# A change to a kernel

A Trainium2 kernel in raw Bass. Each change is traced through the code before it is run; then its result is given, and at the end why.

## The inputs

From the reference program:

~~~python
D_MODEL = 1024
BATCH = 1
SEQ = 512
DEPTH = 1
CHUNK = 64
D_MIX = D_MODEL
SSD_HEADS = 8
SSD_HEAD_DIM = 64
SSD_INNER = SSD_HEADS * SSD_HEAD_DIM
SSD_GROUPS = 2
SSD_STATE = 128
CONV_WIDTH = 4
SSD_CONV_DIM = SSD_INNER + 2 * SSD_GROUPS * SSD_STATE
ATT_HEADS = 8
ATT_HEAD_DIM = 64
ATT_INNER = ATT_HEADS * ATT_HEAD_DIM
Q_BLOCK = 128
N_EXPERT_GROUPS = 4
EXPERTS_PER_GROUP = 4
N_EXPERTS = N_EXPERT_GROUPS * EXPERTS_PER_GROUP
TOP_K = 2
D_FF_EXPERT = 512
DEEPNORM_ALPHA = (2.0 * DEPTH) ** 0.25
DEEPNORM_BETA = (8.0 * DEPTH) ** -0.25
LN_EPS = 1e-5
RMS_EPS = 1e-5
IN_SIZES = (SSD_INNER, SSD_CONV_DIM, SSD_HEADS, ATT_INNER, ATT_INNER, ATT_INNER, ATT_HEADS)
D_IN_PROJ = SSD_INNER + SSD_CONV_DIM + SSD_HEADS + 3 * ATT_INNER + ATT_HEADS
DEPTH_2 = 2
N_MIXERS = 2
N_ATTN_LAYERS = (DEPTH_2 + 1) // 2
N_RWKV_LAYERS = DEPTH_2 // 2
DA_HEADS = 8
DA_HEAD_DIM = D_MODEL // (2 * DA_HEADS)
DA_QBLOCK = 128
RW_HEAD = 64
RW_HEADS = D_MODEL // RW_HEAD
RW_GN_EPS = 64e-5
def setup_inputs(seed=0):
    out = dict(first_inputs(seed))
    for name, value in second_inputs(seed + 1).items():
        if name != "x":
            out[name + "_2"] = value
    return out
def setup_inputs(seed=0):
    import zlib
    import numpy as np
    out = dict(_drawn_inputs(seed))
    spreads = {}
    factors = {'conv_b': 3.993,
     'router_group_b': 5.462,
     'router_expert_b': 5.397,
     'attn_subln_g_2': 6.278,
     'rw_w1_2': 8.0,
     'rw_w2_2': 8.0,
     'rw_a0_2': 5.613,
     'rw_k_k_2': 8.0,
     'rw_k_a_2': 8.0,
     'rw_lnx_g_2': 22.646,
     'rw_lnx_b_2': 23.475,
     'moe_rg_b_2': 6.131,
     'moe_re_b_2': 6.286}
    for name, (base, spread) in spreads.items():
        noise = np.random.default_rng([zlib.crc32(name.encode()), seed]).standard_normal(out[name].shape)
        drawn = base * np.exp(spread * noise) if base else spread * noise
        out[name] = __import__('jax').numpy.asarray(drawn.astype(out[name].dtype))
    for name, factor in factors.items():
        out[name] = (out[name] * factor).astype(out[name].dtype)
    return out
~~~

## The kernel

This version passes the check below. Parts that the changes do not touch are left out, as marked.

~~~python
from contextlib import ExitStack
import numpy as np
import concourse.bass as bass
from concourse import mybir
F32 = mybir.dt.float32
I32 = mybir.dt.int32
U32 = mybir.dt.uint32
ALU = mybir.AluOpType
ACT = mybir.ActivationFunctionType
AX = mybir.AxisListType.X
P = 128
T = 512
D = 1024
NT = T // P
NK = D // P
CH = 512
# ... lines 17 to 21 left out
HEADS = 8
# ... lines 23 to 30 left out
SCALE = HD ** -0.5
# ... lines 32 to 40 left out
        self.sem = sem
        self.total = 0
    def take(self, n):
        base = self.total
        self.total += n
        return base
class Chain:
    def __init__(self, eng, steps):
        self.eng, self.steps = eng, steps
    def __call__(self, ins):
        self.steps.total += 1
        ins.then_inc(self.steps.sem, 1)
        self.eng.wait_ge(self.steps.sem, self.steps.total)
def build(nc, a, out, stop=None):
    ctx = ExitStack()
    with ctx:
        def sb(name, cols, dt=F32):
            return ctx.enter_context(nc.sbuf_tensor(name, [P, cols], dt))
        def signal(name):
            return Signal(ctx.enter_context(nc.semaphore(name)))
        ring = sb("ring", SLOTS * NK * CH)
        x_tok = sb("x_tok", NT * D)[:, :].rearrange("p (j d) -> p j d", j=NT)
        xt_mem = sb("xt_mem", NK * T)
        xT = xt_mem[:, :].rearrange("p (k t) -> p k t", k=NK)
# ... lines 65 to 67 left out
        small = sb("small", 760)
        ps = ctx.enter_context(nc.psum_tensor("ps", [P, 8, 512], F32))
# ... lines 70 to 72 left out
        ident, mask_qk, mask_sq, before, ones, low_ts, low_st, upto_st = (const(n) for n in range(8))
        iota_f = cst[:, 8 * P:8 * P + BLK]
        cols = cst[:, 8 * P + BLK:8 * P + BLK + 64]
        eps_ln = cols[:, 0:1]
        one_col = cols[:, 1:2]
        eps_gn = cols[:, 2:3]
        def view(mem, at, *shape):
            n = int(np.prod(shape))
            v = mem[:, at:at + n]
            if len(shape) == 2:
                return v.rearrange("p (a b) -> p a b", a=shape[0])
            if len(shape) == 3:
                return v.rearrange("p (a b c) -> p a b c", a=shape[0], b=shape[1])
            return v
        def slot(n):
            return ring[:, n * NK * CH:(n + 1) * NK * CH]
        arrived = [signal(f"chunk_arrived{n}") for n in range(SLOTS)]
        arrived_x = [signal(f"third_expert_{kind}_arrived") for kind in ("gate", "up", "down")]
        loaded = signal("params_loaded")
        x_loaded = signal("x_loaded")
        zeroed = signal("ybuf_zeroed")
        consts = signal("consts_ready")
        mm = signal("matmuls_done")
        tr = signal("transposes_done")
        ev = signal("act_evacuated")
        dv = signal("dve_evacuated")
# ... lines 99 to 105 stand in the diff
        pe_a = signal("pe_a_done")
        pe_b = signal("pe_b_done")
        pe_c = signal("pe_c_done")
        act_a = signal("act_a_done")
        act_b = signal("act_b_done")
        dve_a = signal("dve_a_done")
        dve_b = signal("dve_b_done")
        dve_c = signal("dve_c_done")
        def cols_of(w, c0):
            return w.rearrange("(k p) n -> p k n", p=P)[:, :, c0:c0 + CH]
# ... lines 116 to 123 left out
        for n, ws in enumerate((
                [(w_in, (O_Z, O_XS, O_BC, O_Q, O_K, O_V)), (w_out, (0, CH))],
                [(w_qkv, range(0, 3 * D, CH)), (w_o2, (0, CH))],
                [(rkv[0], (0, CH)), (rkv[1], (0, CH)), (rkv[2], (0, CH)), (w_o3, (0, CH))])):
# ... lines 128 to 133 left out
        def load_chunk(eng, n):
            eng.dma_start(chunk_dst(stream[n], n), stream[n]).then_inc(arrived[n % SLOTS].sem, 16)
        def wait_chunk(eng, n):
            eng.wait_ge(arrived[n % SLOTS].sem, 16 * (n // SLOTS + 1))
        gu = a["moe_w_gu_2"]
        gate_src = [a["w_gate"][0], gu[0][:, :, 0:CH], gu[1][:, :, 0:CH]]
        up_src = [a["w_up"][0], gu[0][:, :, CH:D], gu[1][:, :, CH:D]]
# ... lines 141 to 145 left out
        def load_expert_chunk(eng, l, e, j, n):
            src = expert_src(l, e, kinds(n - j)[j])
            eng.dma_start(chunk_dst(src, n), src).then_inc(arrived[n % SLOTS].sem, 16)
        used = {}
        def stream_mixer(sp, first, last):
            for n in range(first, last):
                if n - SLOTS in used:
                    sp.wait_ge(*used[n - SLOTS])
                if stream[n] is not None:
                    load_chunk(sp, n)
                else:
                    l = max(i for i in range(3) if moe_at[i] <= n)
                    load_expert_chunk(sp, l, (n - moe_at[l]) // 3, (n - moe_at[l]) % 3, n)
        def transpose_stage(src, dst):
            t0 = tr.take(NK)
            with nc.Block() as block:
                @block.tensor
                def _(pe):
                    for k in range(NK):
                        for j in range(NT):
                            ins = pe.transpose(ps[:, k, j * P:(j + 1) * P], src(j, k), ident)
                        ins.then_inc(tr.sem, 1)
                @block.scalar
                def _(act):
                    for k in range(0, NK, 2):
                        act.wait_ge(tr.sem, t0 + k + 1)
                        act.activation(dst[:, k, :], ps[:, k, :], ACT.Copy)
                @block.vector
                def _(dve):
# ... lines 175 to 204 stand in the diff
                @block.sync
                def _(sp):
                    stream_mixer(sp, first + SLOTS, first + SLOTS + 2)
# ... lines 208 to 213 stand in the diff
                        for c in range(2):
                            if j == 0:
                                wait_chunk(pe, first + c)
                            w = slot((first + c) % SLOTS).rearrange("p (k n) -> p k n", k=NK)
                            for k in range(NK):
# ... lines 219 to 231 stand in the diff
                            ins = dve.scalar_tensor_tensor(xc, xc, alpha, ps[:, 2 * j + c, :],
                                                           ALU.mult, ALU.add)
# ... lines 234 to 241 stand in the diff
            zeroed.take(16)
            with nc.Block() as block:
                @block.sync
                def _(sp):
                    sp.dma_start(x_tok, a["x"][0].rearrange("(j p) d -> p j d", p=P)).then_inc(x_loaded.sem, 16)
                    stream_mixer(sp, 0, SLOTS)
                    sp.wait_ge(x_loaded.sem, l0 + 16)
                @block.scalar
                def _(act):
                    act.wait_ge(consts.sem, z0 + 1)
                    act.dma_start(ybuf.rearrange("(r p) d -> p r d", p=P),
                                  zeros.unsqueeze(1).to_broadcast([P, ybuf.shape[0] // P, D])).then_inc(zeroed.sem, 16)
                @block.gpsimd
                def _(pool):
# ... lines 256 to 260 left out
                    for m, v in ((ident, 0.0), (mask_qk, 0.0), (mask_sq, 0.0), (before, 1.0), (ones, 1.0),
                                 (low_ts, 1.0), (low_st, 1.0), (upto_st, 1.0)):
                        pool.memset(m, v)
                    pool.memset(eps_ln, LN_EPS)
# ... lines 265 to 268 left out
                    select(ident, 1.0, ALU.not_equal, 0, -1, 1)
# ... lines 270 to 288 left out
        def in_proj_stage():
# ... lines 290 to 296 left out
            l0, c0, m0, e0, z0 = loaded.take(16 * 13), consts.take(1), mm.take(25), ev.take(25), dve_a.take(32)
            first = mixer_at[0]
            for c in range(6):
                used[first + c] = (mm.sem, m0 + 1 + 4 * (c + 1))
            with nc.Block() as block:
                @block.sync
                def _(sp):
                    stream_mixer(sp, first + SLOTS, first + 12)
                @block.gpsimd
                def _(pool):
# ... lines 307 to 312 left out
                    def load(dst, src):
                        pool.dma_start(dst, src).then_inc(loaded.sem, 16)
# ... lines 315 to 327 left out
                    pool.wait_ge(loaded.sem, l0 + 16 * 13)
# ... lines 329 to 332 left out
                def _(pe):
                    pe.wait_ge(loaded.sem, l0 + 16 * 13)
                    for n in range(25):
# ... lines 336 to 338 left out
                        if n == 0:
# ... lines 340 to 342 left out
                            ins.then_inc(mm.sem, 1)
# ... lines 344 to 357 left out
                        ins.then_inc(mm.sem, 1)
                @block.scalar
                def _(act):
                    act.wait_ge(consts.sem, c0 + 1)
                    for n in range(25):
                        act.wait_ge(mm.sem, m0 + n + 1)
# ... lines 364 to 381 left out
                def _(dve):
                    dve.wait_ge(consts.sem, c0 + 1)
                    dve.wait_ge(mm.sem, m0 + 1)
# ... lines 385 to 403 left out
        CB_AT = (0, 512, 896, 1152)
# ... lines 405 to 413 left out
        def decay_stage():
            tmp = xt_mem[0:64, 3072:3584]
            l0, a0, d0 = loaded.take(32), act_a.take(6), dve_a.take(1)
# ... lines 417 to 419 left out
                def _(pool):
                    with nc.allow_non_contiguous_dma("one value per partition"):
                        pool.dma_start(coef[0:HEADS, :], a["a_log"][0].unsqueeze(1)).then_inc(loaded.sem, 16)
                    pool.dma_start(dskip, a["d_skip"][0].partition_broadcast(P)).then_inc(loaded.sem, 16)
                    pool.wait_ge(loaded.sem, l0 + 32)
                @block.scalar
                def _(act):
                    link = Chain(act, act_chain)
                    act.wait_ge(loaded.sem, l0 + 32)
                    act.activation(coef[0:HEADS, :], coef[0:HEADS, :], ACT.Exp).then_inc(act_a.sem, 1)
                    link(act.activation(tmp, gate_u, ACT.Abs))
                    link(act.activation(tmp, tmp, ACT.Exp, scale=-1.0))
                    act.activation(tmp, tmp, ACT.Ln, bias=one_col[0:64, :]).then_inc(act_a.sem, 1)
                    for j in range(NT):
                        act.wait_ge(tr.sem, t0 + j + 1)
                        act.activation(xs_tok[:, j, :], ps[:, j, :], ACT.Copy).then_inc(act_a.sem, 1)
# ... lines 436 to 484 left out
        def ssd_stage():
            eb = [view(xt_mem, 2 * TRI, TRI), view(arena, 4128 + 2048, TRI)]
            gnorm = rows[:, 2 * T:3 * T]
            l0 = loaded.take(16)
            m0, e0, g0 = pe_a.take(4 * HEADS), act_a.take(4 * HEADS + 2), dve_a.take(4 * HEADS)
            y0, d0 = pe_b.take(HEADS), dve_b.take(HEADS)
            k0 = dve_c.take(2)
            with nc.Block() as block:
                @block.gpsimd
                def _(pool):
                    pool.dma_start(gnorm, a["ssd_norm_g"][0].partition_broadcast(P)).then_inc(loaded.sem, 16)
                @block.tensor
                def _(pe):
# ... lines 498 to 510 left out
                    for h in range(HEADS):
# ... lines 512 to 516 left out
                        for j in range(NT):
                            for i in range(j + 1):
                                at = CB_AT[i] + (j - i) * P
# ... lines 520 to 523 left out
                def _(act):
                    for h in range(HEADS):
                        if h >= 2:
                            act.wait_ge(pe_b.sem, y0 + h - 1)
                        for i in range(NT):
                            w = T - i * P
                            act.wait_ge(pe_a.sem, m0 + 4 * h + i + 1)
                            act.activation(eb[h % 2][:, CB_AT[i]:CB_AT[i] + w], ps[:, i, 0:w], ACT.Exp,
                                           bias=neg_c[:, i, h:h + 1]).then_inc(act_a.sem, 1)
# ... lines 533 to 574 left out
        def attention_stage(n_comp, q, k, v, dv_head, put, lam=None, forget=False):
            jobs = HEADS * NT
            prob = [[view(xt_mem, (2 * b + c) * T, T) for c in range(2)] for b in range(2)]
            turned = [view(xt_mem, (4 + b) * T, T) for b in range(2)]
            st = view(small, 696, 2, 8)
            m0, x0, e0, n0 = pe_a.take(jobs * n_comp), dve_a.take(jobs * n_comp), act_a.take(jobs * n_comp), dve_b.take(jobs)
            t0, c0, o0, d0 = tr.take(jobs), act_b.take(jobs), pe_b.take(jobs), dve_c.take(jobs)
# ... lines 582 to 585 left out
            with nc.Block() as block:
# ... lines 587 to 629 left out
                def _(act):
                    for s in range(jobs + 2):
                        if s < jobs:
                            for c in range(n_comp):
# ... lines 634 to 636 left out
                                act.activation(prob[s % 2][c][:, 0:width(s)], score(s, c), ACT.Exp,
                                               bias=st[:, s % 2, 2 + c:3 + c], scale=SCALE,
# ... lines 639 to 675 left out
        def moe_stage(l, alpha, g_src, b_src, last):
# ... lines 677 to 682 left out
            at = [400]
            def take(*shape, dt=F32):
                v = view(arena, at[0], *shape)
                at[0] += int(np.prod(shape))
                return v.bitcast(dt) if dt != F32 else v
# ... lines 688 to 713 left out
            l0, m0, d0, a0 = loaded.total, mm.take(2), dve_a.take(3), act_a.take(2)
# ... lines 715 to 721 left out
            with nc.Block() as block:
# ... lines 723 to 740 left out
                def _(pe):
                    pe.wait_ge(loaded.sem, l0 + 16 * (n_w + 2))
                    for j in range(NT):
                        pe.matmul(ps[:, j, 0:NR], ones[0:1, :], brow, start=True, stop=False)
                        for k in range(NK):
                            ins = pe.matmul(ps[:, j, 0:NR], xT[:, k, j * P:(j + 1) * P], wr[:, k, :],
                                            start=False, stop=(k == NK - 1))
                    ins.then_inc(mm.sem, 1)
                    pe.wait_ge(dve_a.sem, d0 + 3)
                    for j in range(NT):
                        for i in range(j + 1):
                            pe.matmul(ps[:, 4, j * E:(j + 1) * E], before if i == j else ones, pick[:, i, :],
                                      start=(i == 0), stop=(i == j))
                    for i in range(NT):
                        ins = pe.matmul(ps[:, 5, 0:E], ones, pick[:, i, :], start=(i == 0), stop=(i == NT - 1))
                    ins.then_inc(mm.sem, 1)
                @block.scalar
                def _(act):
                    act.wait_ge(dve_a.sem, d0 + 1)
                    act.activation(expo, expo, ACT.Exp).then_inc(act_a.sem, 1)
                    act.wait_ge(dve_a.sem, d0 + 2)
                    act.activation(ratio, ratio, ACT.Exp).then_inc(act_a.sem, 1)
                @block.vector
                def _(dve):
# ... lines 765 to 772 left out
                    dve.wait_ge(mm.sem, m0 + 1)
# ... lines 774 to 776 left out
                    dve.tensor_tensor(expo, gl, bc(gmax, G), ALU.subtract).then_inc(dve_a.sem, 1)
# ... lines 778 to 784 left out
                    dve.tensor_tensor(ratio, m2, m1, ALU.subtract).then_inc(dve_a.sem, 1)
                    dve.tensor_tensor(pick, pick1, pick2, ALU.add).then_inc(dve_a.sem, 1)
                    dve.wait_ge(act_a.sem, a0 + 2)
# ... lines 788 to 792 left out
                    dve.wait_ge(mm.sem, m0 + 2)
# ... lines 794 to 813 left out
            s_hit, s_got, s_rows, s_turned, s_xg, s_gu, s_silu, s_h, s_hturned, s_hT, s_down, s_y, s_even, s_odd, s_slots = (
                signal(f"{n}{l}").sem for n in (
# ... lines 816 to 826 left out
            with nc.Block() as block:
                @block.sync
                def _(sp):
# ... lines 830 to 834 left out
                    def follow(i, q):
                        sp.wait_ge(s_down, value(sp, bass.ds(3 * i + q + 1, 1)))
# ... lines 837 to 847 left out
                    if l < 2:
                        for n in range(mixer_at[l + 1], mixer_at[l + 1] + SLOTS):
                            k = (n - SLOTS - c0) // 3
                            e = 3 * (k // 2) + k % 2
                            sp.wait_ge(s_down, value(sp, slice(e + 1, e + 2)))
                            load_chunk(sp, n)
                @block.tensor
                def _(pe):
# ... lines 856 to 870 left out
                    def expert(i, q):
# ... lines 872 to 884 left out
                        with pe.Fori(start, end) as g:
# ... lines 886 to 896 left out
                            pe.transpose(ps[:, 3, 0:P], hidden, ident).then_inc(s_hturned, 1)
# ... lines 898 to 900 left out
                            pe.wait_ge(s_y, g + 1)
                            for f in range(NT):
                                for q, at in enumerate(quarters):
                                    ins = pe.matmul(ps[at, 4, 0:W], hT[:, f * BLK:(f + 1) * BLK], wd[:, f, q * W:(q + 1) * W],
# ... lines 905 to 912 left out
                def _(act):
                    def take_rows():
                        act.activation(x_rows, ps[:, 0, 0:W].rearrange("p (h c) -> p h c", h=2), ACT.Copy).then_inc(s_rows, 1)
# ... lines 916 to 920 left out
                    with act.Fori(0, pairs) as p:
                        for b in range(2):
# ... lines 923 to 925 left out
                            act.wait_ge(s_got, g + 2)
                            take_rows()
                            act.wait_ge(s_y, g + 2)
# ... lines 929 to 935 stand in the diff
                        dve.tensor_tensor(hit1, mid(iota_f, NT), bc(slots_now[:, 0, :], BLK), ALU.is_equal)
                        dve.tensor_tensor(hit2, mid(iota_f, NT), bc(slots_now[:, 1, :], BLK), ALU.is_equal).then_inc(s_slots, 1)
                        dve.wait_ge(s_slots, g * 2 + 1)
                        dve.tensor_tensor(hit, hit1, hit2, ALU.add).then_inc(s_hit, 1)
                        dve.tensor_scalar(slots_now, slots_now, float(BLK), None, ALU.subtract).then_inc(s_slots, 1)
                        dve.wait_ge(s_slots, g * 2 + 2)
# ... lines 942 to 948 stand in the diff
                    with dve.Fori(0, pairs) as p:
                        for b in range(2):
# ... lines 951 to 959 left out
                            dve.wait_ge(s_down, g + 1)
                            dve.wait_ge(s_stored[b], p * 16 + 16)
# ... lines 962 to 968 stand in the diff
                    for j in range(NT):
# ... lines 970 to 992 stand in the diff
        o2 = view(arena, 3 * NK * T, NT, D)
        lam = cols[:, 8:9]
        lam_rows = rows[:, 0:256].rearrange("p (n d) -> p n d", n=4)
        subln = rows[:, 256:256 + P]
        def qkv_stage():
            first = mixer_at[1]
            m0, e0, l0 = mm.take(24), ev.take(24), loaded.take(32)
            for c in range(6):
                used[first + c] = (mm.sem, m0 + 4 * (c + 1))
            prods = view(rows, 512, 2, HD)
            sums = cols[:, 16:18]
            x0, a0 = dve_a.take(1), act_a.take(1)
            with nc.Block() as block:
                @block.sync
                def _(sp):
                    stream_mixer(sp, first + SLOTS, first + 12)
                @block.gpsimd
                def _(pool):
                    pool.dma_start(lam_rows, a["attn_lambda_2"][0].partition_broadcast(P)).then_inc(loaded.sem, 16)
                    pool.dma_start(subln, a["attn_subln_g_2"][0].partition_broadcast(P)).then_inc(loaded.sem, 16)
                @block.tensor
                def _(pe):
                    for n in range(24):
# ... lines 1016 to 1021 left out
                        for k in range(NK):
                            wj, xj = w[:, k, :], xT[:, k, :]
                            if c < 4:
                                wj = w[:, k, j * P:(j + 1) * P]
                            else:
                                xj = xT[:, k, j * P:(j + 1) * P]
                            lhs, rhs = (wj, xj) if c < 4 else (xj, wj)
                            ins = pe.matmul(ps[:, n % 8, :], lhs, rhs, start=(k == 0), stop=(k == NK - 1))
                        ins.then_inc(mm.sem, 1)
                @block.scalar
                def _(act):
                    act.wait_ge(dve_a.sem, x0 + 1)
                    act.activation(sums, sums, ACT.Exp).then_inc(act_a.sem, 1)
                    for n in range(24):
                        c, j = n // 4, n % 4
                        act.wait_ge(mm.sem, m0 + n + 1)
                        dst = (q2, k2)[c // 2][:, 4 * (c % 2) + j, :] if c < 4 else v2[:, j, (c - 4) * CH:(c - 3) * CH]
                        act.activation(dst, ps[:, n % 8, :], ACT.Copy).then_inc(ev.sem, 1)
                @block.vector
                def _(dve):
                    link = Chain(dve, dve_chain)
                    dve.wait_ge(loaded.sem, l0 + 32)
                    link(dve.tensor_tensor(prods, lam_rows[:, 0:4:2, :], lam_rows[:, 1:4:2, :], ALU.mult))
                    dve.tensor_reduce(sums, prods, AX, ALU.add).then_inc(dve_a.sem, 1)
                    dve.wait_ge(act_a.sem, a0 + 1)
                    link(dve.tensor_tensor(lam, sums[:, 0:1], sums[:, 1:2], ALU.subtract))
                    dve.tensor_scalar(lam, lam, LAMBDA_INIT, None, ALU.add)
        def subln_stage():
            squares = view(xt_mem, 0, NT, D)
            ms = cols[:, 16:48]
            x0, a0 = dve_a.take(1), act_a.take(1)
            heads = "p j (h d) -> p (j h) d"
            with nc.Block() as block:
                @block.scalar
                def _(act):
                    act.wait_ge(dve_a.sem, x0 + 1)
                    act.activation(ms, ms, ACT.Sqrt).then_inc(act_a.sem, 1)
                @block.vector
                def _(dve):
                    link = Chain(dve, dve_chain)
                    o = o2.rearrange(heads, h=DA_HEADS)
                    link(dve.tensor_tensor(squares, o2, o2, ALU.mult))
                    link(dve.tensor_reduce(ms, squares.rearrange(heads, h=DA_HEADS), AX, ALU.add))
                    dve.tensor_scalar(ms, ms, 1.0 / P, RMS_EPS, ALU.mult, ALU.add).then_inc(dve_a.sem, 1)
                    link(dve.tensor_scalar(subln, subln, 1.0 - LAMBDA_INIT, None, ALU.mult))
                    dve.wait_ge(act_a.sem, a0 + 1)
                    link(dve.reciprocal(ms, ms))
                    link(dve.tensor_tensor(o, o, ms.unsqueeze(2).to_broadcast([P, 32, P]), ALU.mult))
                    dve.tensor_tensor(o, o, subln.unsqueeze(1).to_broadcast([P, 32, P]), ALU.mult)
# ... lines 1071 to 1081 left out
        def rkv_stage():
# ... lines 1083 to 1092 left out
            m0, e0, l0 = mm.take(28), ev.take(28), loaded.take(16 * 16)
            x0, c0 = dve_a.take(6), consts.take(1)
            for c in range(6):
                used[first + c] = (mm.sem, m0 + 4 + 4 * (c + 1))
            with nc.Block() as block:
                @block.sync
                def _(sp):
                    stream_mixer(sp, first + SLOTS, first + 8)
                @block.gpsimd
                def _(pool):
                    def load(dst, src):
                        pool.dma_start(dst, src).then_inc(loaded.sem, 16)
# ... lines 1105 to 1120 left out
                def _(dve):
                    link = Chain(dve, dve_chain)
                    dve.tensor_tensor(xx[:, :, 1:T], xT[:, :, 0:T - 1], xT[:, :, 1:T], ALU.subtract)
                    link(dve.tensor_scalar(xx[:, :, 0:1], xT[:, :, 0:1], -1.0, None, ALU.mult))
                    dve.wait_ge(loaded.sem, l0 + 16 * 16)
                    for n, name in enumerate(mixes):
                        if name in "grk":
                            dve.wait_ge(mm.sem, m0 + {"g": 1, "r": 2, "k": 4}[name])
                        for k in range(NK):
                            ins = dve.scalar_tensor_tensor(buf[name][:, k, :], xx[:, k, :], mu[:, mixes[name], k:k + 1],
                                                           xT[:, k, :], ALU.mult, ALU.add)
                        ins.then_inc(dve_a.sem, 1)
                @block.tensor
                def _(pe):
                    pe.wait_ge(loaded.sem, l0 + 16 * 16)
                    order = list(mixes)
                    for n, job in enumerate(jobs):
# ... lines 1138 to 1141 left out
                        pe.wait_ge(dve_a.sem, x0 + order.index(name) + 1)
# ... lines 1143 to 1163 left out
                def _(act):
                    for n, job in enumerate(jobs):
                        act.wait_ge(mm.sem, m0 + n + 1)
                        bank = ps[:, n % 8, :]
                        if n < 4:
                            dst, src, f = ((h_wa[0:64, :], bank[0:64, :], ACT.Tanh), (h_wa[64:128, :], bank[64:128, :], ACT.Copy),
                                           (h_g, bank, ACT.Sigmoid), (h_g2, bank[0:GATE_LORA - P, :], ACT.Sigmoid))[n]
                        else:
                            name, c, j = job
                            src, f = bank, ACT.Copy
                            dst = v3[:, j, c * CH:(c + 1) * CH] if name == "v" else (rT if name == "r" else k3)[:, 4 * c + j, :]
                        act.activation(dst, src, f).then_inc(ev.sem, 1)
        def wkv_stage():
# ... lines 1177 to 1229 left out
            with nc.Block() as block:
# ... lines 1231 to 1258 left out
                def _(pe):
                    def lora(u):
# ... lines 1261 to 1269 left out
                    def turn(i, more):
# ... lines 1271 to 1293 left out
                        for r in range(ROUNDS):
# ... lines 1295 to 1305 left out
                            if more and r == 1:
                                pe.wait_ge(E["sq"], i + 2)
# ... lines 1308 to 1386 left out
                    pe.wait_ge(E["sq"], 1)
                    pe.wait_ge(E["lora"], 1)
# ... lines 1389 to 1395 left out
                def _(act):
                    def sigmoids(n):
                        act.wait_ge(E["lora"], n + 1)
                        act.wait_ge(E["par"], n + 1)
                        act.activation(logd, logd, ACT.Sigmoid, bias=pcol[:, W0:W0 + 1])
                        act.activation(lr, lr, ACT.Sigmoid, bias=pcol[:, A0:A0 + 1]).then_inc(E["sig"], 1)
                    def exponentials(n):
# ... lines 1403 to 1406 left out
                        act.wait_ge(E["ssq"], n + 1)
                        act.activation(heads, heads, ACT.Sqrt).then_inc(E["exp"], 1)
                    def turn(i, more):
                        act.wait_ge(E["turned"], i + 1)
# ... lines 1411 to 1414 left out
                        act.activation(k3[:, bass.ds(i, 1), 0:2 * NT], ps[:, 3, 0:2 * NT].unsqueeze(1), ACT.Copy).then_inc(E["tok"], 1)
                        act.wait_ge(E["yc"], i + 1)
                        act.activation(RQ.rearrange(tile4, j=NT), R_T, ACT.Copy)
                        for r in range(ROUNDS):
                            for u in range(8):
                                act.wait_ge(p_sq, i * 8 * ROUNDS + 8 * r + u + 1)
                                act.activation(XX[:, u, :], ps[:, u, 0:2 * P], ACT.Copy).then_inc(a_sq, 1)
# ... lines 1422 to 1430 left out
                        act.activation(Y0, ps[:, 4, :].rearrange("p (j e c) -> p j e c", j=NT, e=2), ACT.Copy).then_inc(E["y0c"], 1)
# ... lines 1432 to 1435 left out
                def _(dve):
# ... lines 1437 to 1444 left out
                    def squares(n, link):
# ... lines 1446 to 1448 left out
                        dve.tensor_tensor(norm, kk, kk, ALU.mult).then_inc(E["sq"], 1)
                    def log_decays(n, link):
# ... lines 1451 to 1453 left out
                        dve.tensor_tensor(before_d, cum, logd, ALU.subtract).then_inc(E["shift"], 1)
                        link(dve.tensor_scalar(K_T, lr, 1.0, pcol[:, K_A:K_A + 1], ALU.subtract, ALU.mult))
                        link(dve.scalar_tensor_tensor(K_T, K_T, 1.0, tile_of(k3, n), ALU.add, ALU.mult))
                    def inverse_norms(n, link):
                        dve.wait_ge(E["exp"], n + 1)
                        link(dve.tensor_scalar(heads, heads, 1e-12, None, ALU.max))
                        link(dve.reciprocal(heads, heads))
                        dve.tensor_copy(norm.rearrange("p (j e c) -> p j e c", j=NT, e=2),
                                        heads.unsqueeze(3).to_broadcast([P, NT, 2, HD])).then_inc(E["inverse"], 1)
                    def operands(n, link):
                        dve.scalar_tensor_tensor(A_T, kk.rearrange(tile4, j=NT), -1.0, before_d.rearrange(tile4, j=NT), ALU.mult, ALU.mult)
                        link(dve.tensor_tensor(B_T, kk, lr, ALU.mult))
                        dve.tensor_tensor(B_T, B_T, inv, ALU.mult)
# ... lines 1467 to 1473 stand in the diff
                        dve.wait_ge(E["low"], i + 1)
                        dve.tensor_tensor(XX[:, :, 0:P], ps[:, 4:6, :].rearrange("p b (u c) -> p (b u) c", u=4),
# ... lines 1476 to 1484 left out
                        for r in range(ROUNDS):
                            for u in range(8):
# ... lines 1487 to 1493 left out
                                    ins = unit_kk(u)
                                if r == 3:
# ... lines 1496 to 1510 stand in the diff
                            dve.wait_ge(E[done], 2 * i + 2)
                            dve.tensor_copy(dst[:, 4:8, :], ps[:, bank, :].rearrange("p (u c) -> p u c", u=4)).then_inc(E[taken], 1)
# ... lines 1513 to 1520 left out
                        for half in range(2):
                            dve.wait_ge(E["mn"], 2 * i + 1 + half)
                            for e in range(2):
                                dve.tensor_tensor(mt[rows_of(e), :, half, e * HD:(e + 1) * HD],
                                                  ps[rows_of(e), 5 + half, 0:NT * HD].rearrange("p (j i) -> p j i", j=NT),
                                                  ident[rows_of(e), rows_of(e)].unsqueeze(1).to_broadcast([HD, NT, HD]), ALU.add)
# ... lines 1527 to 1539 left out
                        for e in range(2):
                            for h in range(2):
                                ins = dve.tensor_tensor(tile_of(rT, i)[rows_of(h), :].rearrange("p (j e v) -> p j e v", j=NT, e=2)[:, :, e, :],
# ... lines 1543 to 1549 stand in the diff
                    dve.wait_ge(E["first_lora"], 1)
                    for u in range(8):
                        ins = take_lora(u)
                    ins.then_inc(E["lora"], 1)
                    log_decays(0, link)
                    dve.wait_ge(E["first_sums"], 1)
                    take_sums().then_inc(E["ssq"], 1)
# ... lines 1557 to 1562 left out
                    assert link.at == PREPARE_LINKS, link.at
                    turns(dve, turn)
            consts.take(1)
        def wkv_out_stage():
            y = arena[:, 0:NK * T].rearrange("p (n v) -> p n v", v=HD)
            by_tile = "p (c j v) -> p c j v"
            yc = arena[:, 0:NK * T].rearrange(by_tile, c=NK, j=NT)
# ... lines 1570 to 1574 left out
            l0, x0, a0, m0 = loaded.take(64), dve_a.take(1), act_a.take(1), mm.take(2 * NT)
            def by_channel(row):
                return row.rearrange("p (c v) -> p c v", c=NK).unsqueeze(2).to_broadcast([P, NK, NT, P])
            with nc.Block() as block:
                @block.sync
                def _(sp):
                    stream_mixer(sp, mixer_at[2] + 8, mixer_at[2] + 12)
                @block.gpsimd
                def _(pool):
                    for dst, src in ((g2a, a["rw_g2_2"][0][0:P]), (g2b[0:GATE_LORA - P, :], a["rw_g2_2"][0][P:GATE_LORA]),
                                     (ln_g, a["rw_lnx_g_2"][0].partition_broadcast(P)),
                                     (ln_b, a["rw_lnx_b_2"][0].partition_broadcast(P))):
                        pool.dma_start(dst, src).then_inc(loaded.sem, 16)
                @block.tensor
                def _(pe):
                    pe.wait_ge(loaded.sem, l0 + 64)
                    for n in range(2 * NT):
                        j, c = n // 2, n % 2
                        pe.matmul(ps[:, n, :], h_g[:, j * P:(j + 1) * P], g2a[:, c * CH:(c + 1) * CH], start=True, stop=False)
                        pe.matmul(ps[:, n, :], h_g2[:, j * P:(j + 1) * P], g2b[0:GATE_LORA - P, c * CH:(c + 1) * CH],
                                  start=False, stop=True).then_inc(mm.sem, 1)
                @block.scalar
                def _(act):
                    act.wait_ge(dve_a.sem, x0 + 1)
                    act.activation(var, var, ACT.Sqrt, bias=eps_gn).then_inc(act_a.sem, 1)
                @block.vector
                def _(dve):
# ... lines 1602 to 1615 left out
                    dve.wait_ge(act_a.sem, a0 + 1)
                    link(dve.reciprocal(var, var))
                    link(dve.tensor_tensor(y, y, var.unsqueeze(2).to_broadcast(wide), ALU.mult))
                    dve.wait_ge(loaded.sem, l0 + 64)
# ... lines 1620 to 1622 left out
                    for n in range(2 * NT):
                        j, c = n // 2, n % 2
                        dve.wait_ge(mm.sem, m0 + n + 1)
                        dve.tensor_tensor(yc[:, 4 * c:4 * c + 4, j, :], yc[:, 4 * c:4 * c + 4, j, :],
                                          ps[:, n, :].rearrange("p (c v) -> p c v", c=4), ALU.mult)
        def store_stage():
            o0 = stored.take(16)
            with nc.Block() as block:
                @block.sync
                def _(sp):
                    sp.dma_start(out[0].rearrange("(j p) d -> p j d", p=P), x_tok).then_inc(stored.sem, 16)
                    sp.wait_ge(stored.sem, o0 + 16)
        def program():
# ... lines 1636 to 1666 left out
            transpose_stage(lambda j, k: y3[:, k, j, :], mT3)
            project_out_stage(2, ALPHA_2, mT3, a["ln1_g_2"][1], a["ln1_b_2"][1])
            if stop == "h3":
# ... lines 1670 to 1676 stand in the diff
        "attn_subln_g_2", "rw_mu_2", "rw_w_rkv_2", "rw_w_o_2", "rw_w0_2", "rw_w1_2", "rw_w2_2", "rw_a0_2", "rw_a1_2",
        "rw_a2_2", "rw_g1_2", "rw_g2_2", "rw_k_k_2", "rw_k_a_2", "rw_r_k_2", "rw_lnx_g_2", "rw_lnx_b_2",
        "rw_v0_2", "rw_v1_2", "rw_v2_2",
# ... lines 1680 to 1697 left out
~~~

## The check

Each version is built for the chip and then run in the instruction-level simulator with its race detector on. The run must end, and the outputs must be finite and agree with the reference within bounds. A version can fail by a data race, a semaphore race, a deadlock, NaN or inf, wrong values, a read of memory that it has not written, or a refusal by the build. The simulator fills memory that was never written with NaN and refuses most reads of bytes that still belong to an earlier tile.

## Change 1, to the kernel above

~~~diff
--- before.py
+++ after.py
@@ -99,7 +99,9 @@
         dve_chain = signal("dve_chain")
         act_chain = signal("act_chain")
         pool_chain = signal("pool_chain")
-        ln_done = signal("ln_done")
+        scaled = signal("norm_scaled")
+        ln_done = signal("norm_done")
+        rows_in = signal("expert_rows_gathered")
         stat = signal("variance_ready")
         sq = signal("deviation_ready")
         stored = signal("output_stored")
@@ -175,30 +177,66 @@
                     for k in range(1, NK, 2):
                         dve.wait_ge(tr.sem, t0 + k + 1)
                         dve.tensor_copy(dst[:, k, :], ps[:, k, :])
-        mean_var = view(small, 0, 32)
+        spot = small[:, 0:1]
         g_row, b_row = view(rows, 0, D), view(rows, D, D)
-        def normalise(dve, link, j, sq_at):
-            xj = x_tok[:, j, :]
-            st = mean_var[:, 16:28]
+        lnx = small[:, 720:760]
+        mean_var = view(lnx, 0, NT, 4)
+        sums = view(lnx, 16, 2, 12)
+        def measure(dve, link, j):
             for c in range(2):
-                ins = dve.bn_stats(st[:, 6 * c:6 * c + 6], xj[:, c * CH:(c + 1) * CH])
+                ins = dve.bn_stats(sums[:, j % 2, 6 * c:6 * c + 6], x_tok[:, j, c * CH:(c + 1) * CH])
             link(ins)
-            dve.bn_aggr(mean_var[:, 0:2], st).then_inc(stat.sem, 1)
-            dve.wait_ge(sq.sem, sq_at + j + 1)
-            link(dve.reciprocal(mean_var[:, 3:4], mean_var[:, 2:3]))
-            link(dve.tensor_scalar(xj, xj, mean_var[:, 0:1], mean_var[:, 3:4], ALU.subtract, ALU.mult))
-            link(dve.tensor_tensor(xj, xj, g_row, ALU.mult))
-            link(dve.tensor_tensor(xj, xj, b_row, ALU.add))
-        def deviations(act, stat_at):
-            for j in range(NT):
-                act.wait_ge(stat.sem, stat_at + j + 1)
-                act.activation(mean_var[:, 2:3], mean_var[:, 1:2], ACT.Sqrt, bias=eps_ln).then_inc(sq.sem, 1)
+            dve.bn_aggr(mean_var[:, j, 0:2], sums[:, j % 2, :]).then_inc(stat.sem, 1)
+        def scale(dve, link, j, n0):
+            xj, mv = x_tok[:, j, :], mean_var[:, j, :]
+            dve.wait_ge(sq.sem, n0["sq"] + j + 1)
+            link(dve.reciprocal(mv[:, 3:4], mv[:, 2:3]))
+            link(dve.tensor_scalar(xj, xj, mv[:, 0:1], mv[:, 3:4], ALU.subtract, ALU.mult))
+            ins = dve.tensor_tensor(xj, xj, g_row, ALU.mult)
+            if j == NT - 1:
+                link(ins)
+                ins = dve.tensor_tensor(xj, xj, b_row, ALU.add)
+            ins.then_inc(scaled.sem, 1)
+        def norm_tiles(dve, link, update, n0):
+            for j in range(NT + 1):
+                if j < NT:
+                    update(j)
+                    measure(dve, link, j)
+                if j > 0:
+                    scale(dve, link, j - 1, n0)
+        def deviation(act, j, n0):
+            act.wait_ge(stat.sem, n0["stat"] + j + 1)
+            act.activation(mean_var[:, j, 2:3], mean_var[:, j, 1:2], ACT.Sqrt, bias=eps_ln).then_inc(sq.sem, 1)
+        def shift_tiles(pool, n0):
+            for j in range(NT - 1):
+                pool.wait_ge(scaled.sem, n0["scaled"] + j + 1)
+                pool.tensor_tensor(x_tok[:, j, :], x_tok[:, j, :], b_row, ALU.add).then_inc(ln_done.sem, 1)
+        def wait_tile(eng, j, n0):
+            if j < NT - 1:
+                eng.wait_ge(ln_done.sem, n0["ln_done"] + j + 1)
+            else:
+                eng.wait_ge(scaled.sem, n0["scaled"] + NT)
+        def turn_tile(pe, j, n0):
+            wait_tile(pe, j, n0)
+            for c in range(2):
+                for k in range(4):
+                    at = (4 * c + k) * P
+                    ins = pe.transpose(ps[:, 2 * j + c, k * P:(k + 1) * P], x_tok[:, j, at:at + P], ident)
+                ins.then_inc(tr.sem, 1)
+        def take_tile(act, j, n0):
+            for c in range(2):
+                act.wait_ge(tr.sem, n0["tr"] + 2 * j + c + 1)
+                act.activation(xT[:, 4 * c:4 * c + 4, j * P:(j + 1) * P],
+                               ps[:, 2 * j + c, :].rearrange("p (k t) -> p k t", k=4), ACT.Copy)
+        def norm_bases(turned):
+            return {"stat": stat.take(NT), "sq": sq.take(NT), "scaled": scaled.take(NT), "ln_done": ln_done.take(NT - 1),
+                    "tr": tr.take(2 * NT if turned else 0)}
         def load_norm_rows(pool, g_src, b_src):
             pool.dma_start(g_row, g_src.partition_broadcast(P)).then_inc(loaded.sem, 16)
             pool.dma_start(b_row, b_src.partition_broadcast(P)).then_inc(loaded.sem, 16)
         def project_out_stage(l, alpha, mT, g_src, b_src):
             first = moe_at[l] - 2
-            m0, s0, q0, l0 = mm.take(2 * NT), stat.take(NT), sq.take(NT), loaded.take(32)
+            m0, l0, n0 = mm.take(2 * NT), loaded.take(32), norm_bases(True)
             for c in range(2):
                 used[first + c] = (mm.sem, m0 + 2 * NT - 1 + c)
             with nc.Block() as block:
@@ -208,6 +246,7 @@
                 @block.gpsimd
                 def _(pool):
                     load_norm_rows(pool, g_src, b_src)
+                    shift_tiles(pool, n0)
                 @block.tensor
                 def _(pe):
                     for j in range(NT):
@@ -219,13 +258,22 @@
                                 ins = pe.matmul(ps[:, 2 * j + c, :], mT[:, k, j * P:(j + 1) * P], w[:, k, :],
                                                 start=(k == 0), stop=(k == NK - 1))
                             ins.then_inc(mm.sem, 1)
+                        if j >= 2:
+                            turn_tile(pe, j - 2, n0)
+                    for j in range(NT - 2, NT):
+                        turn_tile(pe, j, n0)
                 @block.scalar
                 def _(act):
-                    deviations(act, s0)
+                    for j in range(NT):
+                        deviation(act, j, n0)
+                        if j >= 2:
+                            take_tile(act, j - 2, n0)
+                    for j in range(NT - 2, NT):
+                        take_tile(act, j, n0)
                 @block.vector
                 def _(dve):
                     link = Chain(dve, dve_chain)
-                    for j in range(NT):
+                    def update(j):
                         for c in range(2):
                             dve.wait_ge(mm.sem, m0 + 2 * j + c + 1)
                             xc = x_tok[:, j, c * CH:(c + 1) * CH]
@@ -234,8 +282,7 @@
                         link(ins)
                         if j == 0:
                             dve.wait_ge(loaded.sem, l0 + 32)
-                        normalise(dve, link, j, q0)
-            transpose_stage(lambda j, k: x_tok[:, j, k * P:(k + 1) * P], xT)
+                    norm_tiles(dve, link, update, n0)
         zeros = view(arena, 14368, D)
         def start_stage():
             l0, z0 = x_loaded.take(16), consts.take(1)
@@ -929,7 +976,7 @@
                             act.dma_start(rows_at(g), y_sb[:, b, :]).then_inc(s_stored[b], 16)
                     for b in range(2):
                         act.wait_ge(s_stored[b], pairs * 16 + 16)
-                    act.activation(mean_var[:, 4:5], eps_ln, ACT.Copy)
+                    act.activation(spot, eps_ln, ACT.Copy)
                 @block.vector
                 def _(dve):
                     def select(g):
@@ -942,7 +989,7 @@
                     def take_inputs():
                         dve.tensor_copy(xg.rearrange("p k s -> p (k s)"), ps[:, 1, 0:W]).then_inc(s_xg, 1)
                     pairs = value(dve, slice(E + 2, E + 3), high=MAXB // 2)
-                    dve.memset(mean_var[:, 5:6], 0.0).then_inc(s_y, 1)
+                    dve.memset(spot, 0.0).then_inc(s_y, 1)
                     select(0)
                     dve.wait_ge(s_turned, 1)
                     take_inputs()
@@ -962,7 +1009,8 @@
                             dve.tensor_copy(y_sb[:, b, :], ps[:, 4, 0:W]).then_inc(s_y, 1)
             for x in arrived_x:
                 x.take(16 * (E // 3))
-            r0, s0, q0, l1 = loaded.take(16 * 8), stat.take(NT), sq.take(NT), loaded.take(32)
+            r0, l1, x0, n0 = loaded.take(32), rows_in.take(16 * 2 * NT), act_a.take(NT), norm_bases(not last)
+            o0 = stored.take(16 * NT) if last else 0
             with nc.Block() as block:
                 @block.gpsimd
                 def _(pool):
@@ -970,23 +1018,45 @@
                         for n, y in enumerate((y1, y2)):
                             pool.indirect_dma_start(out=y[:, j, :], out_offset=None, in_=ybuf,
                                                     in_offset=bass.IndirectOffsetOnAxis(ap=slots_i[:, n, j:j + 1], axis=0))\
-                                .then_inc(loaded.sem, 16)
-                    load_norm_rows(pool, g_src, b_src)
+                                .then_inc(rows_in.sem, 16)
+                        if j == 0:
+                            load_norm_rows(pool, g_src, b_src)
+                    shift_tiles(pool, n0)
                 @block.scalar
                 def _(act):
-                    deviations(act, s0)
+                    for j in range(NT):
+                        act.activation(x_tok[:, j, :], x_tok[:, j, :], ACT.Copy, scale=alpha).then_inc(act_a.sem, 1)
+                    for j in range(NT):
+                        deviation(act, j, n0)
+                        if j >= 2 and not last:
+                            take_tile(act, j - 2, n0)
+                    if not last:
+                        for j in range(NT - 2, NT):
+                            take_tile(act, j, n0)
                 @block.vector
                 def _(dve):
                     link = Chain(dve, dve_chain)
-                    dve.wait_ge(loaded.sem, l1 + 32)
-                    for j in range(NT):
+                    def update(j):
                         xj = x_tok[:, j, :]
-                        link(dve.tensor_scalar(xj, xj, alpha, None, ALU.mult))
+                        dve.wait_ge(act_a.sem, x0 + j + 1)
+                        dve.wait_ge(rows_in.sem, l1 + 32 * (j + 1))
                         link(dve.scalar_tensor_tensor(xj, y1[:, j, :], w1[:, j:j + 1], xj, ALU.mult, ALU.add))
                         link(dve.scalar_tensor_tensor(xj, y2[:, j, :], w2[:, j:j + 1], xj, ALU.mult, ALU.add))
-                        normalise(dve, link, j, q0)
-            if not last:
-                transpose_stage(lambda j, k: x_tok[:, j, k * P:(k + 1) * P], xT)
+                        if j == 0:
+                            dve.wait_ge(loaded.sem, r0 + 32)
+                    norm_tiles(dve, link, update, n0)
+                if last:
+                    @block.sync
+                    def _(sp):
+                        for j in range(NT):
+                            wait_tile(sp, j, n0)
+                            sp.dma_start(out[0, j * P:(j + 1) * P, :], x_tok[:, j, :]).then_inc(stored.sem, 16)
+                        sp.wait_ge(stored.sem, o0 + 16 * NT)
+                else:
+                    @block.tensor
+                    def _(pe):
+                        for j in range(NT):
+                            turn_tile(pe, j, n0)
         q2 = view(arena, 0, DA_HEADS, T)
         k2 = view(arena, NK * T, DA_HEADS, T)
         v2 = view(arena, 2 * NK * T, NT, D)
@@ -1467,7 +1537,7 @@
                         dve.tensor_tensor(R_T, tile_of(rT, n).rearrange(tile4, j=NT), decay.rearrange(tile4, j=NT), ALU.mult)
                         link(dve.scalar_tensor_tensor(rkr, tile_of(rT, n), pcol[:, R_K:R_K + 1], K_T, ALU.mult, ALU.mult))
                         link(dve.tensor_tensor(K_T, K_T, inv, ALU.mult))
-                        dve.memset(mean_var[:, 5:6], 0.0).then_inc(E["ops"], 1)
+                        dve.memset(spot, 0.0).then_inc(E["ops"], 1)
                     def turn(i, more):
                         link = LoopChain(dve, chain_v, PREPARE_LINKS, i, TURN_LINKS)
                         link(dve.tensor_copy(p_end, decay[:, RC - 1::RC]))
@@ -1496,15 +1566,15 @@
                                     ins = dve.tensor_copy(RH[:, u, HD:P], ps[:, u, 3 * P:3 * P + HD])
                                 ins.then_inc(d_tt, 1)
                             if more and r == 0:
-                                dve.memset(mean_var[:, 5:6], 0.0).then_inc(E["lora"], 1)
+                                dve.memset(spot, 0.0).then_inc(E["lora"], 1)
                             if more and r == 1:
-                                dve.memset(mean_var[:, 5:6], 0.0).then_inc(E["ssq"], 1)
+                                dve.memset(spot, 0.0).then_inc(E["ssq"], 1)
                             if more and r == 0:
                                 log_decays(i + 1, link)
                             if more and r == 1:
                                 inverse_norms(i + 1, link)
                             if more and r == 2:
-                                link(dve.memset(mean_var[:, 5:6], 0.0))
+                                link(dve.memset(spot, 0.0))
                                 dve.wait_ge(E["tok"], i + 1)
                                 operands(i + 1, link)
                         for bank, dst, done, taken in ((2, QC, "q", "qc2"), (6, Z, "z", "zc2")):
@@ -1543,7 +1613,7 @@
                                                         ps[rows_of(h), 6 + e, :].rearrange("p (j v) -> p j v", j=NT)[:, :, rows_of(h)],
                                                         Y0[rows_of(h), :, e, :], ALU.add)
                         ins.then_inc(E["yc"], 1)
-                    dve.memset(mean_var[:, 5:6], 0.0).then_inc(E["yc"], 1)
+                    dve.memset(spot, 0.0).then_inc(E["yc"], 1)
                     dve.wait_ge(consts.sem, c0)
                     link = LoopChain(dve, chain_v, 0, 0, 0)
                     squares(0, link)
@@ -1670,7 +1740,8 @@
                 return
             moe_stage(2, ALPHA_2, a["ln2_g_2"][1], a["ln2_b_2"][1], True)
         program()
-        store_stage()
+        if stop:
+            store_stage()
 _INS = ["x", "w_in", "b_in", "conv_w", "conv_b", "a_log", "d_skip", "ssd_norm_g", "w_out", "ln1_g", "ln1_b",
         "router_group_w", "router_group_b", "router_expert_w", "router_expert_b", "w_gate", "w_up", "w_down",
         "ln2_g", "ln2_b", "ln1_g_2", "ln1_b_2", "ln2_g_2", "ln2_b_2", "attn_w_qkv_2", "attn_w_o_2", "attn_lambda_2",
~~~

### Trace

1. The hunks in order.
 - Signals: `scaled`, a renamed `ln_done` and `rows_in` are added.
 - Norm helpers: `spot` = `small[:, 0:1]`. `lnx` = `small[:, 720:760]` holds `mean_var` [4,4] and `sums` [2,12]. Normalising is split over DVE, ACT, Pool and PE, with PSUM banks 2j and 2j+1 and `xT`.
 - `project_out_stage`: the transposes move into the block, and bases come from `norm_bases(True)`.
 - Dummy writes in the expert and wkv stages go to `spot`.
 - End of `moe_stage`: the gathers count on `rows_in`, ACT scales by alpha, DVE waits per tile, and the last layer stores `out` from SP.
 - Tail: `store_stage()` runs only under `stop`.

2. Space in `lnx`: `mean_var` takes 4*4 = 16 columns and `sums` takes 2*12 = 24, so 720+40 = 760, exactly the width of `small`. Attention's `st` covers 696 to 711. Other users of `small` stand in left-out lines. Nothing printed overlaps.

3. Can `spot` race in the expert stage, where ACT and DVE formerly used different columns? DVE issues `dve.memset(spot, 0.0).then_inc(s_y, 1)` first, so s_y = 1. ACT passes `act.wait_ge(s_y, g + 2)` in its loop before it writes `spot` at the end. For g = 0 that needs s_y = 2, which follows the memset on DVE. The wait orders the pair. In wkv only DVE is printed writing `spot`.

4. DVE order in `norm_tiles`: j = 0 does update(0), measure(0). j = 1 does update(1), measure(1), scale(0). j = 2 continues with scale(1), and j = 4 is only scale(3). Does `sums[:, 0, :]` for tile 2 overwrite bytes that `bn_aggr` of tile 0 still reads? scale(0) waits `sq` n0+1. ACT raises that after `stat` n0+1, which is `bn_aggr(0)`'s own increment. Tile 2's statistics come after scale(0), so that reuse is ordered. In `measure`, `link(ins)` guards bn_aggr.

5. Counts: `stat` and `sq` take 4 and rise 4 times each. `scaled` takes 4: tiles 0 to 2 increment on the g multiply, and tile 3 on the b add. `ln_done` takes 3, and Pool adds for j = 0, 1, 2. `tr` takes 8 with turning, from two increments per tile. `wait_tile` uses `scaled`+4 for tile 3. They balance. Pool's `tensor_tensor` has only SBUF operands, so it is legal, and `b_row` has landed because DVE waited on `loaded` before `scaled` could rise.

6. Deadlock in `project_out_stage`? PE runs matmuls for j = 0, 1, 2, then turn(0), which needs ln_done 1. That needs scaled 1, DVE scale(0), and sq 1 from deviation(0). From PE, DVE needs only mm for tiles 0 and 1 to reach it. ACT runs deviation 0, 1, 2 and then take(0), which needs tr 2 from turn(0). Deviation(2) needs only matmul 2, issued before turn(0). Matmul 3 follows turn(0), and nothing that turn(0) waits for needs it. The last trips, turn(2) and turn(3), follow scale(2) and scale(3). No cycle exists.

7. PSUM: turn(j-2) writes banks 2(j-2) and 2(j-2)+1. DVE's reads of those banks precede the linked scale and therefore `ln_done`. At j = 2 PE has used banks 4 and 5 while turn(0) uses 0 and 1. ACT reads a bank only after its `tr` increment. Bank collisions are excluded.

8. `xT` is now written while later matmuls still read `mT`. Where `mT` lives is partly left out. If it were `xT` itself, take(j-2) would write only columns of tile j-2, whose matmuls precede its `tr` increment. Another aliasing layout cannot be judged here.

9. Alpha in the moe ending: ACT increments `act_a` once per tile, four in all, and `act_a.take(NT)` matches. DVE waits `x0 + j + 1` before touching `xj`. ACT completes its increments in order on its strict FIFO queue, so tile j is identified.

10. Gathers: the removed line `dve.wait_ge(loaded.sem, l1 + 32)` waited for the whole total, eight gathers plus two rows. The new lines are `.then_inc(rows_in.sem, 16)` on all eight gathers and `dve.wait_ge(rows_in.sem, l1 + 32 * (j + 1))`. Is 32 reached only by tile 0's two gathers? Pool issues y1[0], y2[0], two row loads, y1[1], y2[1] and so on with no wait between them, so up to eight are in flight on one semaphore.

11. The Trainium skill's page on DMA says that each of up to 16 engines posts its own +1, that nothing orders DMAs across engines, and that two in-flight DMAs sharing a semaphore can satisfy a wait meant for the first. With tile 0's gathers at 31 of 32 and one engine already finished with y1[1], the count is 32 while part of y2[0] has not landed. DVE would then read it. For j = 1 the threshold is 64, and tile 2's or 3's increments can fill it. For j = 3 it is 128, the full total, which is exact. ACT's alpha wait covers none of the gathers; DVE passes `loaded` r0+32 only after its reads of tile 0's rows, and the gathers of tiles 1 and 2 are issued after the row loads. `loaded` itself is waited at its full total of two DMAs, which is sound. The question stays open for the first three waits.

12. Elsewhere the printed code keeps such streams apart: `arrived` has one semaphore per slot and `s_stored[b]` one per buffer, and the 13-load and 16-load groups are waited at their totals. The first partial wait on a shared DMA semaphore in printed lines is this one.

13. Last layer: SP waits `wait_tile` for each tile, issues four stores, and waits `o0 + 64`, the full total. Only the full count is tested, so those increments are unambiguous. With no `stop`, the skipped `store_stage` is replaced by these stores.

14. Ranking: the arithmetic, banks and chains come out ordered. The fault met first is the tile-by-tile `rows_in` wait in the first `moe_stage`, present in the code on every schedule as a wait that different increments can meet. Stale bytes in y1 or y2 are its possible data consequence. The forecast is a semaphore race. The remaining doubt is whether the detector treats gathers of one Pool queue as finishing in order.

Verdict before the run: it fails with a semaphore race (chance of passing: 24 in 100).

### Result

The version failed with a semaphore race.

~~~text
SemaphoreRace: DVE (I-3504) waits for semaphore $122 expert_rows_gathered >= 32, which can be met by Pool (I-3440) (incremented it to 16), Pool (I-3443) (incremented it to 32) and also by Pool (I-3460) (incremented it to 112), Pool (I-3463) (incremented it to 128): on hardware the wait may pass after either.
~~~

## Trying a fix

Steps 10 and 11 found it. `expert_rows_gathered` is `rows_in`; 16 and 32 are tile 0's gathers, while 112 and 128 are tile 3's, in flight together. A repair needs one semaphore per tile, waited at that tile's full 32, so all eight gathers can remain in flight.

~~~diff
--- before.py
+++ after.py
@@ -102,5 +102,5 @@
         scaled = signal("norm_scaled")
         ln_done = signal("norm_done")
-        rows_in = signal("expert_rows_gathered")
+        rows_in = [signal(f"expert_rows_gathered{j}") for j in range(NT)]
         stat = signal("variance_ready")
         sq = signal("deviation_ready")
@@ -1010,5 +1010,5 @@
             for x in arrived_x:
                 x.take(16 * (E // 3))
-            r0, l1, x0, n0 = loaded.take(32), rows_in.take(16 * 2 * NT), act_a.take(NT), norm_bases(not last)
+            r0, l1, x0, n0 = loaded.take(32), [r.take(32) for r in rows_in], act_a.take(NT), norm_bases(not last)
             o0 = stored.take(16 * NT) if last else 0
             with nc.Block() as block:
@@ -1019,5 +1019,5 @@
                             pool.indirect_dma_start(out=y[:, j, :], out_offset=None, in_=ybuf,
                                                     in_offset=bass.IndirectOffsetOnAxis(ap=slots_i[:, n, j:j + 1], axis=0))\
-                                .then_inc(rows_in.sem, 16)
+                                .then_inc(rows_in[j].sem, 16)
                         if j == 0:
                             load_norm_rows(pool, g_src, b_src)
@@ -1040,5 +1040,5 @@
                         xj = x_tok[:, j, :]
                         dve.wait_ge(act_a.sem, x0 + j + 1)
-                        dve.wait_ge(rows_in.sem, l1 + 32 * (j + 1))
+                        dve.wait_ge(rows_in[j].sem, l1[j] + 32)
                         link(dve.scalar_tensor_tensor(xj, y1[:, j, :], w1[:, j:j + 1], xj, ALU.mult, ALU.add))
                         link(dve.scalar_tensor_tensor(xj, y2[:, j, :], w2[:, j:j + 1], xj, ALU.mult, ALU.add))
~~~

Each wait now needs both gathers of its own tile, and no other tile can raise that count. The next layer's increments follow a stage in which DVE has waited for every total, so its bases of 32 per layer hold. Three more semaphores are needed; the total rests on left-out lines but likely fits among the 256 on the core, of which some are reserved. The greater doubt is a hidden fault, such as `y1` or `y2` sharing bytes with `xT`, which is now written earlier. Chance of passing: 77 in 100.

The patched version passed the check.

The run confirms that the patched version passes the whole check in the simulator; it was not run on a chip. The patch cures the fault: each wait now asks for the full 32 of its own tile, with no added wait. It gives up no overlap, only three further semaphores. The forecast's doubts about the semaphore total and about `y1` or `y2` sharing bytes with `xT` were guesses at left-out lines, and neither showed. The printed code shows no other place to mend.

## Why change 1 failed

The deciding rule comes from the message and from the Trainium skill's DMA page: a wait is safe at the full total of the DMAs that share its semaphore, not at a part of it while all are in flight. Before the change the gathers shared `loaded`, but DVE waited once at `l1 + 32`, 160 above `r0`. That page reports stale data seen on trn2, so a chip could read stale rows here (not run).

The trace in hindsight. The forecast was right, and steps 10 and 11 decided it: of the thresholds 32, 64, 96 and 128, only 128 is a full total.

The result settles step 14's doubt: the checker does not take gathers from Pool as finishing in order. Step 14's "the first `moe_stage`" is borne out: the message names no layer, but its threshold 32 is `l1 + 32` with `l1` = 0, which only the first `rows_in.take` gives. Step 2 on other users of `small` and step 8 on where `mT` lives rested on left-out lines. The patched version keeps those lines and passed in the simulator.

To carry over. When one wait for a full DMA total is split into waits per tile, check whether DMAs in flight for later tiles share the semaphore. If they do and are to stay in flight together, give each tile its own semaphore, waited at the full count of that tile's DMAs.
